# A change to a kernel

A Trainium2 kernel in raw Bass. Each change is traced through the code before it is run; then its result is given, and at the end why.

## The inputs

From the reference program:

~~~python
D_MODEL = 1024
BATCH = 1
SEQ = 512
DEPTH = 1
NSA_HEADS = 8
NSA_KV_HEADS = 2
NSA_HEAD_DIM = 64
NSA_GROUP = NSA_HEADS // NSA_KV_HEADS
NSA_WIDTH = NSA_HEADS * NSA_HEAD_DIM
CMP_BLOCK = 32
CMP_STRIDE = 16
SLC_BLOCK = 64
SLC_TOPK = 16
WINDOW = 512
Q_BLOCK = 128
FORCE_SCORE = 1e4
NEG_INF = -1e30
RWKV_HEADS = 8
RWKV_HEAD_DIM = 64
RWKV_WIDTH = RWKV_HEADS * RWKV_HEAD_DIM
DECAY_RANK = 64
ICLR_RANK = 64
VRES_RANK = 32
GATE_RANK = 128
LNX_EPS = 1e-5 * RWKV_HEAD_DIM
D_FF = 2816
CONV_WIDTH = 3
EPS = 1e-6
NSA_Q_COLS = NSA_WIDTH
NSA_KV_COLS = NSA_KV_HEADS * NSA_HEAD_DIM
NSA_GATE_COLS = NSA_HEADS * 3
RWKV_SPLITS = (RWKV_WIDTH, RWKV_WIDTH, RWKV_WIDTH, DECAY_RANK, ICLR_RANK, GATE_RANK)
RWKV_COLS = sum(RWKV_SPLITS)
MERGE_COLS = 2 * D_MODEL
IN_SPLITS = (NSA_Q_COLS, NSA_KV_COLS, NSA_KV_COLS, NSA_KV_COLS, NSA_KV_COLS, NSA_KV_COLS, NSA_KV_COLS, NSA_GATE_COLS, RWKV_COLS, MERGE_COLS)
IN_COLS = sum(IN_SPLITS)
DEPTH_2 = 2
N_MIXERS = 4
N_MOD = 9
def setup_inputs(seed=0):
    out = dict(first_inputs(seed))
    for name, value in second_inputs(seed + 1).items():
        if name != "x":
            out[name + "_2"] = value
    return out
def setup_inputs(seed=0):
    import zlib
    import numpy as np
    out = dict(_drawn_inputs(seed))
    spreads = {}
    factors = {'qk_gain': 5.349,
     'cmp_pe': 4.624,
     'rwkv_k_k': 5.445,
     'rwkv_ln_b': 8.0,
     'diff_lambda_2': 3.183,
     'diff_subln_g_2': 3.251}
    for name, (base, spread) in spreads.items():
        noise = np.random.default_rng([zlib.crc32(name.encode()), seed]).standard_normal(out[name].shape)
        drawn = base * np.exp(spread * noise) if base else spread * noise
        out[name] = __import__('jax').numpy.asarray(drawn.astype(out[name].dtype))
    for name, factor in factors.items():
        out[name] = (out[name] * factor).astype(out[name].dtype)
    return out
~~~

## The kernel

This version passes the check below. Parts that the changes do not touch are left out, as marked.

~~~python
from contextlib import ExitStack
import numpy as np
import concourse.bass as bass
from concourse import mybir
F32 = mybir.dt.float32
F32R = mybir.dt.float32r
I32 = mybir.dt.int32
ALU = mybir.AluOpType
ACT = mybir.ActivationFunctionType
AX = mybir.AxisListType
P = 128
S = 512
TT = S // P
D = 1024
KD = D // P
FF = 2816
# ... lines 17 to 22 stand in the diff
HD = 64
DIFF_HEADS = 8
NEG = -1e30
DECAY = float(np.exp(-0.5))
# ... lines 27 to 31 left out
PAIRS = 4
# ... lines 33 to 47 left out
NCST = _at
def level_halves():
    return [("a", 0), ("b", 4)]
RW_PE_HEAD = ["w", "a", "kss", "krs", "g", "bonus", "tokA", "tokB", "tokV", "P10", "P11", "P12", "tokK", "P13"]
RW_PE_REST = (["P20", "+w", "+a", "P23", "P21", "P22", "X0a", "X0b", "A1a", "A1b", "+kss", "Y1a", "Y1b", "X1a", "X1b",
# ... lines 53 to 56 left out
RW_ACT_HEAD = ["sw", "a", "kkq", "kstd", "Ep", "En", "Em", "D", "g", "tokA", "tokB", "tokV", "tokK"]
RW_ACT_REST = ["+sw", "+a", "+kkq", "X0a", "X0b", "A1a", "A1b", "+kstd", "X1a", "X1b", "A2a", "A2b", "+Ep", "+En",
# ... lines 59 to 72 left out
RW_PE, RW_ACT, RW_DVE = (pair_steps(RW_PE_HEAD, RW_PE_REST), pair_steps(RW_ACT_HEAD, RW_ACT_REST),
# ... lines 74 to 81 left out
def upto(steps, name):
    return steps.index(name) + 1
class Segment:
    def __init__(self, name, first, tile, shapes, tiles):
        self.name, self.first, self.tile, self.shapes, self.tiles = name, first, tile, shapes, tiles
# ... lines 87 to 99 left out
    for name, shapes, tiles in order:
# ... lines 101 to 103 left out
def build(nc, A, out, first_block=True, second_block=True, dump=None):
    seg = plan_stream(first_block, second_block)
    units = [(s, n) for s in seg.values() for n in range(len(s.shapes))]
    with ExitStack() as ctx:
        def sb(name, shape, dt=F32, on=ctx):
            return on.enter_context(nc.sbuf_tensor(name, shape, dt))
        def sem(name):
            return ctx.enter_context(nc.semaphore(name))
        cst = sb("cst", [P, NCST])
        vec = sb("vec", [P, NVEC])
        eps = sb("eps", [P, 2])
        zero = sb("zero", [P, 1])
        xT = sb("xT", [P, KD, S])
        h_hi = sb("h_hi", [P, KD, S], F32R)
        h_lo = sb("h_lo", [P, KD, S], F32R)
        stage = sb("stage", [P, NSTAGE, SLOT])
# ... lines 120 to 129 stand in the diff
            mod_w = sb("mod_w", [P, 2, D])
            mod_four = sb("mod_four", [P, 4])
            scales = sb("scales", [P, 2, 3, KD])
            gates = sb("gates", [P, 2, 3, KD])
            lam_in = sb("lam_in", [P, 4 * HD])
# ... lines 135 to 142 left out
            orstd = sb("orstd", [P, DIFF_HEADS * TT])
        ident, ones = cst[:, 0:128], cst[:, 128:256]
# ... lines 145 to 147 left out
        psum = ctx.enter_context(nc.psum_tensor("psum", [P, 8, S], F32))
        tables = sem("tables")
        x_in = sem("x_in")
        filled = sem("filled")
        loaded = [sem(f"loaded{n}") for n in range(NSTAGE)]
        hi_done = sem("hi_done")
        lo_done = sem("lo_done")
        unit_done = sem("unit_done")
        x_ready = sem("x_ready")
# ... lines 157 to 164 stand in the diff
        hlo_done = sem("hlo_done")
        silu_done = sem("silu_done")
# ... lines 167 to 177 left out
        padded = sem("padded")
        win_done = sem("win_done")
        diff_done = sem("diff_done")
        diff_hi = sem("diff_hi")
# ... lines 182 to 192 left out
        o_done = sem("o_done")
        osq_done = sem("osq_done")
# ... lines 195 to 201 stand in the diff
        olo_done = sem("olo_done")
        xt_done = sem("xt_done")
        if first_block:
            ns_in, ns2_in, rw_in = sem("ns_in"), sem("ns2_in"), sem("rw_in")
            ns_pe, ns_act, ns_dve = sem("ns_pe"), sem("ns_act"), sem("ns_dve")
            rw_pe, rw_act, rw_dve = sem("rw_pe"), sem("rw_act"), sem("rw_dve")
# ... lines 208 to 217 left out
        def phase(*tensors):
            with ExitStack() as own:
                return [sb(n, shape, dt, own) for n, shape, dt in tensors]
        if first_block:
# ... lines 222 to 253 left out
            rexp_k = norm_t[:, 0].rearrange("p (t n) -> p t n", t=TT)
            rmask = norm_t[:, 1]
            stri = mask8[:, 0:2 * P]
            lmask = mask8[:, 2 * P:].rearrange("p (l n) -> p l n", l=6)
# ... lines 258 to 272 stand in the diff
        y_out, out_tok = phase(("y_out", [P, 2, S], F32), ("out_tok", [P, TT, D], F32))
        def repeat(eng, start, count, body):
            if count == 1:
                body(start)
            elif count > 1:
                with eng.Fori(start, start + count) as i:
                    body(i)
        def fixed(c, i):
            return (c + 4 * i, 0) if isinstance(i, int) else (c, i)
        def shape_of(c):
            s, n = units[c]
            return s.shapes[n]
        def slot(buf, c, kt, cols, ring):
# ... lines 286 to 294 stand in the diff
        last_norm = 8
        if not second_block:
            NORM[8] = 2
        def source(c, i=0):
            s, n = units[c]
            kt, cols = s.shapes[n]
# ... lines 301 to 308 left out
            if s.name == "merge":
                w, at = [("w_merge", n // 4), ("w_merge", 8 + n // 4), ("proj_nsa", n // 4), ("proj_rwkv", n // 4)][n % 4]
# ... lines 311 to 315 left out
        def _(sp):
# ... lines 317 to 322 left out
            def load(c, i=0):
                c, i = fixed(c, i)
                kt, cols = shape_of(c)
# ... lines 326 to 328 left out
            for s in seg.values():
                if s.name == "mix_in":
# ... lines 331 to 339 left out
                    sp.wait_ge(no_done, NSA_HEADS)
                    for dst, src in ((low_up[:], "low_up"), (g_up[:], "g_up"), (rmask, "rmask"),
                                     (AR[:].rearrange("p t a n -> p (t a n)"), "masks")):
                        sp.dma_start(dst, A[src]).then_inc(rw_in, 16)
                    for n in range(14, 25):
                        load(s.first + n)
# ... lines 346 to 358 stand in the diff
            for tt in range(2):
                sp.wait_ge(out_copied, 8)
                sp.dma_start(out.rearrange("(t p) d -> p t d", p=P)[:, 2 * tt:2 * tt + 2, :],
                             out_tok[:, 2 * tt:2 * tt + 2, :]).then_inc(stored, 16)
            sp.wait_ge(stored, 32)
        @block.gpsimd
        def _(pool):
# ... lines 366 to 368 left out
            def mod_load(t):
                for e in range(2):
                    if not (isinstance(t, int) and t == 0):
                        pool.wait_ge(mod_done, t + e - 1)
                    pool.dma_start(mod_w[:, e], A["mod_w"][bass.ds(t + e, 1)].rearrange(
                        "a p n -> (a p) n")).then_inc(mod_in[e], 16)
            if second_block:
# ... lines 376 to 381 stand in the diff
                c, i = fixed(c, i)
                if c >= NU:
                    return
                kt, cols = shape_of(c)
                act.wait_ge(loaded[c % NSTAGE], 16 * (c // NSTAGE + 1 + i))
                if not (isinstance(i, int) and c < 2):
                    act.wait_ge(unit_done, c + 4 * i - 1)
                act.activation(w_hi[:, c % 2, 0:kt * cols], stage[:, c % NSTAGE, 0:kt * cols],
                               ACT.Copy).then_inc(hi_done, 1)
            def square(n_norm, k):
                at = KD * NORM[n_norm] + k
# ... lines 393 to 403 stand in the diff
                    act.wait_ge(t_done, at + 1)
                    act.activation(h_hi[:, k], norm_t[:, k % 2], ACT.Identity, bias=shift(k)).then_inc(hhi_done, 1)
            def up(f):
                s, pairs = seg[f"up{f}"], PAIR[f]
                def body(i):
                    for q in range(2):
# ... lines 410 to 414 left out
                        else:
                            act.wait_ge(unit_done, s.first + 4 * i + 2 * q + 1)
                            act.activation(s_buf[:, q], bank(s.tile + 2 * q), ACT.Silu).then_inc(silu_done, 1)
                        hi(s.first + 2 * q + 3, i)
                        act.wait_ge(hid_done, p + 1)
                        act.activation(hid_hi[:, bass.ds(2 * i + q, 1), :].rearrange("p a n -> p (a n)"), hid[:, q],
                                       ACT.Copy).then_inc(hidhi_done, 1)
                for start, count in UP_RUNS[f]:
                    repeat(act, start, count, body)
# ... lines 424 to 435 stand in the diff
            act.wait_ge(tables, 64 if second_block else 32)
            if second_block:
                act.activation(c_act[:], c_act[:], ACT.Silu).then_inc(c_done, 1)
# ... lines 439 to 446 left out
            if first_block:
# ... lines 448 to 580 left out
                for p in range(PAIRS):
# ... lines 582 to 606 left out
                    rw(p, "vstd", act.activation(kst[:].rearrange("p t c -> p (t c)"), psum[:, 1, 0:8], ACT.Sqrt,
                                                 bias=eps[:, 1:2], scale=1.0 / HD))
# ... lines 609 to 628 left out
            if second_block:
                def shift(layer, which):
                    return lambda k: modv[:, layer, 24 * which + k:24 * which + k + 1]
                root(2)
                act.wait_ge(mod_vec, 1)
                round_h(2, shift(0, 0))
# ... lines 635 to 653 stand in the diff
                down(2, 5)
                root(5)
                act.wait_ge(mod_vec, 2)
                round_h(5, shift(1, 0))
# ... lines 658 to 669 left out
                for m in range(4 * DIFF_HEADS + 2):
                    if m < 4 * DIFF_HEADS:
# ... lines 672 to 674 left out
                        for c in range(2):
                            act.activation(E[:, m % 2, c], psum[:, 2 * (m % 2) + c, :], ACT.Exp,
                                           bias=nmax[:, m % 2, c:c + 1],
                                           accum_out=esum[:, m % 2, c:c + 1]).then_inc(exp_done, 1)
                    if m >= 2:
# ... lines 680 to 684 left out
                        act.activation(PT[:, h % 2, :, j * P:(j + 1) * P],
                                       psum[:, 4 + g % 2, :].rearrange("p (t n) -> p t n", t=TT),
                                       ACT.Copy).then_inc(pt_done, 1)
                for h in range(DIFF_HEADS):
# ... lines 689 to 695 stand in the diff
                for h in range(DIFF_HEADS):
                    act.wait_ge(ot_done, h + 1)
                    act.activation(h_hi[:, h], norm_t[:, h % 2], ACT.Copy).then_inc(ohi_done, 1)
                mixed_out("attn_out", 7)
# ... lines 700 to 704 left out
            for k in range(KD):
                act.wait_ge(xt_done, k + 1)
                act.activation(out_tok[:, :, k * P:(k + 1) * P],
                               psum[:, k % 4, :].rearrange("p (t n) -> p t n", t=TT), ACT.Copy).then_inc(out_copied, 1)
        @block.vector
        def _(dve):
            def lo(c, i=0):
                c, i = fixed(c, i)
                if c >= NU:
                    return
                kt, cols = shape_of(c)
# ... lines 716 to 730 stand in the diff
                            dve.wait_ge(hlo_done, base + k - 1)
                        dve.scalar_tensor_tensor(out=norm_t[:, k % 2], in0=xT[:, k], scalar=scale(k),
                                                 in1=psum[:, 5, :], op0=ALU.mult, op1=ALU.mult).then_inc(t_done, 1)
                    if k >= 1:
                        dve.wait_ge(hhi_done, base + k)
                        dve.scalar_tensor_tensor(out=h_lo[:, k - 1], in0=norm_t[:, (k - 1) % 2], scalar=shift(k - 1),
                                                 in1=h_hi[:, k - 1].bitcast(F32), op0=ALU.add,
                                                 op1=ALU.subtract).then_inc(hlo_done, 1)
            def mod(t, i=0):
                if not second_block or isinstance(i, int) and t + 4 * i >= 2 * MOD_TILES:
                    return
                dve.wait_ge(mod_in[t % 2], 16 * (t // 2 + 1) + 32 * i)
                if isinstance(i, int):
                    dst = modv[:].rearrange("p a b -> p (a b)")[:, t + 4 * i:t + 4 * i + 1]
                else:
                    dst = mod_four[:, (t - MOD_AT["up1"]) % 4:(t - MOD_AT["up1"]) % 4 + 1]
                dve.tensor_tensor_reduce(out=mod_w[:, t % 2], in0=mod_w[:, t % 2], in1=c_act[:], scale=1.0, scalar=0.0,
                                         op0=ALU.mult, op1=ALU.add,
                                         accum_out=dst).then_inc(mod_done, 1)
            def mod_vectors(layer):
# ... lines 751 to 754 left out
                for which in range(3):
                    cols = modv[:, layer, 24 * which:24 * which + 24]
# ... lines 757 to 803 left out
                        dve.tensor_copy(modv[:].rearrange("p a b -> p (a b)")[:, bass.ds(MOD_AT["up1"] + 4 * i, 4)],
                                        mod_four[:]).then_inc(mod_put, 1)
# ... lines 806 to 808 left out
            def add_to_x(s, n, last_unit, gate):
                dve.wait_ge(unit_done, last_unit + 1)
                dve.scalar_tensor_tensor(out=xT[:, n], in0=bank(s.tile + n), scalar=gate(n), in1=xT[:, n],
                                         op0=ALU.mult, op1=ALU.add).then_inc(x_ready, 1)
            def down(f, gate):
# ... lines 814 to 830 stand in the diff
            dve.wait_ge(tables, 64 if second_block else 32)
            if second_block:
                for n in range(2):
                    a = lam_in[:, 2 * n * HD:(2 * n + 1) * HD]
                    dve.tensor_tensor_reduce(out=raw[:, n, 0:HD], in0=a, in1=lam_in[:, (2 * n + 1) * HD:(2 * n + 2) * HD],
                                             scale=1.0, scalar=0.0, op0=ALU.mult, op1=ALU.add,
# ... lines 837 to 1044 left out
                            step("A", dve.scalar_tensor_tensor(out=AR[:, :, 0, :], in0=tiles(tC[:]), scalar=-1.0,
                                                               in1=tiles(tD), op0=ALU.mult, op1=ALU.mult))
# ... lines 1047 to 1121 left out
                    step("yn", dve.scalar_tensor_tensor(out=tC[:], in0=tC[:], scalar=v("ln_w", p), in1=psum[:, 1, :],
                                                        op0=ALU.mult, op1=ALU.mult))
# ... lines 1124 to 1154 left out
            if second_block:
# ... lines 1156 to 1162 left out
                def scale(layer, which):
                    return lambda k: scales[:, layer, which, k:k + 1]
                def shift(layer, which):
                    return lambda k: modv[:, layer, 24 * which + k:24 * which + k + 1]
                def gate(layer, which):
                    return lambda k: gates[:, layer, which, k:k + 1]
                dve.wait_ge(mod_vec, 1)
                norm(2, scale(0, 0), shift(0, 0))
# ... lines 1171 to 1222 stand in the diff
                if first_block:
                    mod_vectors(1)
                dve.wait_ge(mod_vec, 2)
                norm(5, scale(1, 0), shift(1, 0))
# ... lines 1227 to 1232 left out
                for n in range(25):
# ... lines 1234 to 1239 left out
                    if n >= 9:
                        m = n - 1
                        dst = (k_t if m < 16 else q_t)[:, m % 8]
# ... lines 1243 to 1255 left out
                for m in range(M + 3):
# ... lines 1257 to 1274 left out
                    if m >= 6 and (m - 6) % 4 == 0 or m == M + 2:
                        h = (m - 6) // 4
                        dve.wait_ge(pv_done, h + 1)
                        dve.tensor_copy(o_raw[:, h], psum[:, 6, :]).then_inc(o_done, 1)
                dve.wait_ge(ostd_done, 1)
                dve.reciprocal(orstd[:], ostd[:]).then_inc(orstd_done, 1)
                dve.wait_ge(orstd_done, 1)
                for h in range(DIFF_HEADS + 2):
# ... lines 1283 to 1292 stand in the diff
                        if g >= 2:
                            dve.wait_ge(olo_done, g - 1)
                        dve.scalar_tensor_tensor(out=norm_t[:, g % 2], in0=o_raw[:, g], scalar=sub_gain[:, 0:1],
                                                 in1=psum[:, 5 + g % 2, :], op0=ALU.mult,
                                                 op1=ALU.mult).then_inc(ot_done, 1)
                    if h >= 2:
                        g = h - 2
                        dve.wait_ge(ohi_done, g + 1)
                        dve.tensor_tensor(h_lo[:, g], norm_t[:, g % 2], h_hi[:, g].bitcast(F32),
                                          ALU.subtract).then_inc(olo_done, 1)
                mixed_out("attn_out", gate(1, 1))
                norm(7, scale(1, 2), shift(1, 2))
# ... lines 1305 to 1317 stand in the diff
                dve.scalar_tensor_tensor(out=y_out[:, k % 2], in0=xT[:, k], scalar=v("final_g", k),
                                         in1=psum[:, 5, :], op0=ALU.mult, op1=ALU.mult).then_inc(t_done, 1)
        @block.tensor
        def _(pe):
            def product(c, i, k_tiles, acts, tile, start, stop):
                c, i = fixed(c, i)
                kt, cols = shape_of(c)
                pe.wait_ge(lo_done, c + 4 * i + 1)
                wh, wl = slot(w_hi, c, kt, cols, 2), slot(w_lo, c, kt, cols, 2)
                a_hi, a_lo = acts
                dst = bank(tile)[0:cols, :]
                for n, k in enumerate(k_tiles):
                    pe.matmul(dst, wh[:, n], a_hi[:, k], start=start and n == 0, stop=False)
                    pe.matmul(dst, wh[:, n], a_lo[:, k], start=False, stop=False)
                    m = pe.matmul(dst, wl[:, n], a_hi[:, k], start=False, stop=stop and n == kt - 1)
                m.then_inc(unit_done, 1)
# ... lines 1334 to 1374 stand in the diff
                    if n < 4:
                        pe.wait_ge(hid_done, pairs + KF)
                    else:
                        pe.wait_ge(x_ready, KD * NORM[n_norm] + n - 3)
                    for j, (k0, kt) in enumerate(DOWN):
                        pe.wait_ge(hidlo_done, pairs + k0 + kt)
# ... lines 1381 to 1384 left out
            def mixed_out(name, n_norm, operands):
                s = seg[name]
                for n in range(KD):
                    if n >= 4:
                        pe.wait_ge(x_ready, KD * NORM[n_norm] + n - 3)
                    operands(n)
                    if n >= 1:
                        sum_squares(n_norm, n - 1)
                sum_squares(n_norm, KD - 1)
# ... lines 1394 to 1403 left out
            if first_block:
# ... lines 1405 to 1421 left out
                evac = ["q0", "q1", "q2", "q3", "kx", "vx", "ks", "vs", "kw", "vw"]
                for n in range(11):
# ... lines 1424 to 1431 stand in the diff
                made("vw")
                ns("vw", turn(cols_of(5), raw_n[:, 1]))
# ... lines 1434 to 1592 left out
                for p in range(PAIRS):
# ... lines 1594 to 1669 left out
                    for hb in range(2):
                        hd = slice(HD * hb, HD * hb + HD)
                        for t in range(TT):
                            m = 4 * hb + t
                            dst = psum[hd, 7, t * P:(t + 1) * P]
# ... lines 1675 to 1689 left out
                    head(p + 1, "tokK", "P13")
                    made(p, "vrexp")
# ... lines 1692 to 1698 stand in the diff
                        tile = s.tile + 4 * n + j
# ... lines 1700 to 1709 left out
                    product(seg["mix_out"].first + n, 0, range(KD), (y_hi, y_lo), seg["mix_out"].tile + n, True, True)
# ... lines 1711 to 1714 left out
            if second_block:
# ... lines 1716 to 1734 left out
                s = seg["qkv"]
                for n in range(25):
                    if n < 24:
# ... lines 1738 to 1745 stand in the diff
                        pe.wait_ge(raw_done, m + 1)
                        if m >= 10:
                            pe.wait_ge(roped, 3 * (m - 9))
                        elif m >= 2:
# ... lines 1750 to 1789 left out
                weigh(DIFF_HEADS - 1)
# ... lines 1791 to 1806 stand in the diff
                                                          seg["attn_out"].tile + n, True, True))
# ... lines 1808 to 1811 left out
            base = KD * NORM[last_norm]
# ... lines 1813 to 1824 left out
def constants():
# ... lines 1826 to 1834 left out
    cst = np.concatenate([eye, np.ones((P, P), np.float32), pair, perm], axis=1)
    inv = (1.0 / (np.float32(500000.0) ** (np.arange(0, rot, 2, dtype=np.float32) / np.float32(rot)))).astype(np.float32)
    ang = (np.arange(S, dtype=np.float32)[:, None] * inv[None, :]).astype(np.float32)
    rope = np.zeros((P, 2, S), np.float32)
    rope[:, 0] = 1.0
    for h in range(2):
        for s in range(2):
            rows = slice(HD * h + half * s, HD * h + half * (s + 1))
# ... lines 1843 to 1850 stand in the diff
    gain = np.concatenate([x["qk_gain"][0], x["qk_gain"][0]], axis=1)
# ... lines 1852 to 1871 left out
    qkv = units_of(x["diff_w_qkv_2"], KD)
# ... lines 1873 to 1910 left out
    A = {n: nc.dram_tensor(f"in_{n}", a.shape, mybir.dt.from_np(a.dtype), kind="ExternalInput").ap()
         for n, a in arrays.items()}
# ... lines 1913 to 1916 left out
~~~

## The check

Each version is built for the chip and then run in the instruction-level simulator with its race detector on. The run must end, and the outputs must be finite and agree with the reference within bounds. A version can fail by a data race, a semaphore race, a deadlock, NaN or inf, wrong values, a read of memory that it has not written, or a refusal by the build. The simulator fills memory that was never written with NaN and refuses most reads of bytes that still belong to an earlier tile. The race detector takes semaphore waits and drains, with what follows from them, as order. Queue order serves between TensorE's matmuls and transposes, except in the row-tile case below; on another engine it does not order a compute instruction's write after an earlier compute instruction's read, whatever the distance. It also counts as data races, when nothing orders them, two engines on one PSUM bank and 32-partition quadrant, reads included; two matmuls from different row tiles of one tiling mode into one bank and quadrant; and two Pool instructions in which different Q7 cores both read or both write the same 16 partitions, the cores being counted from each operand's start partition. A wait on an engine's compute instruction covers its earlier compute instructions. Most reads of SBUF or PSUM bytes last written under another tensor's name are refused, padding included.

## Change 1, to the kernel above

~~~diff
--- before.py
+++ after.py
@@ -17,6 +17,7 @@
 KF = FF // P
 DOWN = [(0, 8), (8, 7), (15, 7)]
 SLOT = KD * P
+LAG = 3
 NSTAGE = 4
 EPS = 1e-6
 MOD_TILES = 72
@@ -120,10 +121,10 @@
         w_hi = sb("w_hi", [P, 2, SLOT], F32R)
         w_lo = sb("w_lo", [P, 2, SLOT], F32R)
         norm_t = sb("norm_t", [P, 2, S])
-        sq = norm_t
         std = sb("std", [P, TT])
+        warm_out = sb("warm_out", [P, 1])
         rstd = sb("rstd", [P, TT])
-        rdiag = sb("rdiag", [P, 2, TT, P])
+        rexp = sb("rexp", [P, 2, TT, P])
         if second_block:
             modv = sb("modv", [P, 2, 72])
             c_act = sb("c_act", [P, D])
@@ -157,8 +158,9 @@
         sq_done = sem("sq_done")
         ssq_done = sem("ssq_done")
         std_done = sem("std_done")
+        warmed = sem("warmed")
         rstd_done = sem("rstd_done")
-        rdiag_done = sem("rdiag_done")
+        rexp_done = sem("rexp_done")
         rbc_done = sem("rbc_done")
         t_done = sem("t_done")
         hhi_done = sem("hhi_done")
@@ -195,7 +197,7 @@
         ossq_done = sem("ossq_done")
         ostd_done = sem("ostd_done")
         orstd_done = sem("orstd_done")
-        odiag_done = sem("odiag_done")
+        orexp_done = sem("orexp_done")
         obc_done = sem("obc_done")
         ot_done = sem("ot_done")
         ohi_done = sem("ohi_done")
@@ -258,15 +260,16 @@
             o_hi, o_lo, y_hi, y_lo = mixer_phase(
                 ("o_hi", [P, KD, S], F32R), ("o_lo", [P, KD, S], F32R), ("y_hi", [P, KD, S], F32R),
                 ("y_lo", [P, KD, S], F32R))
-            sg = rdiag[:].rearrange("p a t n -> p a (t n)")
+            sg = rexp[:].rearrange("p a t n -> p a (t n)")
             y_t = norm_t[:, 0]
             mixer.close()
         x_tok, = phase(("x_tok", [P, TT, D], F32))
         hid_hi, hid_lo, s_buf, hid, taps = phase(
             ("hid_hi", [P, KF, S], F32R), ("hid_lo", [P, KF, S], F32R),
             ("s_buf", [P, 2, S], F32), ("hid", [P, 2, S], F32), ("taps", [P, 2, S], F32))
-        hp, win, icnt, diff = phase(("hp", [P, 2, S + 16], F32), ("win", [P, 2, 4, S + 16], F32),
-                                    ("icnt", [P, 4, S], F32), ("diff", [P, 2, S], F32))
+        hp, win, icnt, diff, psq = phase(
+            ("hp", [P, 2, 2, S + 16], F32), ("win", [P, 2, 2, S + 16], F32), ("icnt", [P, 4 * 16], F32),
+            ("diff", [P, 2, 2, S], F32), ("psq", [P, 2, S], F32))
         q_t, k_t, v_tok, rope, raw, E, PT, o_raw = phase(
             ("q_t", [P, KD, S], F32), ("k_t", [P, KD, S], F32), ("v_tok", [P, TT, D], F32), ("rope", [P, 2, S], F32),
             ("raw", [P, 2, S], F32), ("E", [P, 2, 2, S], F32), ("PT", [P, 2, TT, S], F32), ("o_raw", [P, DIFF_HEADS, S], F32))
@@ -286,9 +289,11 @@
             return buf[:, c % ring, 0:kt * cols].rearrange("p (k n) -> p k n", k=kt)
         def bank(c):
             return psum[:, c % 4, :]
+        def sq(n_norm, k):
+            return (psq if n_norm == 4 else norm_t)[:, k % 2]
         UP_RUNS = {
             f: [(0, 1), (1, 9), (10, 1)] for f in range(5)}
-        MOD_AT = {"mix_in": 0, "merge": 25, "mix_out": 57, "down0": 65, "up1": 89, "down1": 133}
+        MOD_AT = {"mix_in": 0, "merge": 25, "mix_out": 57, "down0": 64, "up1": 85, "down1": 129}
         PAIR = {f: KF * (f - (0 if first_block else 1)) for f in range(5)}
         NORM = {n: n - (0 if first_block else 2) for n in range(9)}
         ffns = ([0] if first_block else []) + ([1, 2, 3, 4] if second_block else [])
@@ -346,13 +351,13 @@
                 elif s.name.startswith("up"):
                     repeat(sp, 0, KF // 2, lambda i: [load(s.first + j, i) for j in range(4)])
                 else:
-                    if s.name == "pool":
-                        sp.wait_ge(unit_done, s.first)
-                        sp.dma_start(icnt[:], A["icnt"].to_broadcast([P, 4, S])).then_inc(tables, 16)
-                    if s.name == "qkv":
-                        sp.wait_ge(unit_done, s.first)
-                        sp.dma_start(rope[:], A["rope"]).then_inc(tables, 16)
                     for n in range(len(s.shapes)):
+                        if n == NSTAGE and s.name == "pool":
+                            sp.wait_ge(unit_done, s.first)
+                            sp.dma_start(icnt[:], A["icnt"].to_broadcast([P, 4 * 16])).then_inc(tables, 16)
+                        if n == NSTAGE and s.name == "qkv":
+                            sp.wait_ge(unit_done, s.first)
+                            sp.dma_start(rope[:], A["rope"]).then_inc(tables, 16)
                         if s.name == "merge" and n == 2:
                             sp.wait_ge(rw_dve, upto(RW_DVE, ("o", PAIRS - 1)))
                         load(s.first + n)
@@ -376,6 +381,10 @@
                 mod_load(0)
                 with pool.Fori(1, MOD_TILES) as i:
                     mod_load(2 * i)
+                for k in range(KD):
+                    pool.wait_ge(diff_hi, k + 1)
+                    pool.tensor_tensor(h_lo[:, k], diff[:, k // 2 % 2, k % 2], h_hi[:, k].bitcast(F32),
+                                       ALU.subtract).then_inc(hlo_done, 1)
         @block.scalar
         def _(act):
             def hi(c, i=0):
@@ -393,11 +402,19 @@
                 act.wait_ge(x_ready, at + 1)
                 if at >= 2:
                     act.wait_ge(ssq_done, at - 1)
-                act.activation(sq[:, k % 2], xT[:, k], ACT.Square).then_inc(sq_done, 1)
+                act.activation(sq(n_norm, k), xT[:, k], ACT.Square).then_inc(sq_done, 1)
+            def warm(func):
+                if warm_count[0]:
+                    act.wait_ge(warmed, warm_count[0])
+                warm_count[0] += 1
+                act.activation(warm_out[:], eps[:, 0:1], func).then_inc(warmed, 1)
+            warm_count = [0]
             def root(n_norm):
                 at = KD * NORM[n_norm]
                 act.wait_ge(ssq_done, at + KD)
                 act.activation(std[:], psum[:, 4, 0:TT], ACT.Sqrt, bias=eps[:, 0:1], scale=1.0 / D).then_inc(std_done, 1)
+                if n_norm in (1, 2, 4, 5, 7):
+                    warm(ACT.Silu)
             def round_h(n_norm, shift):
                 for k in range(KD):
                     at = KD * NORM[n_norm] + k
@@ -424,12 +441,16 @@
             def down(f, n_norm):
                 s = seg[f"down{f}"]
                 for n in range(KD):
+                    if n == 1:
+                        warm(ACT.Sqrt)
                     for j in range(3):
                         hi(s.first + 3 * n + j + 2)
                     square(n_norm, n)
-            def mixed_out(name, n_norm):
+            def mixed_out(name, n_norm, tiles=range(KD)):
                 s = seg[name]
-                for n in range(KD):
+                for n in tiles:
+                    if n == 0:
+                        warm(ACT.Sqrt)
                     hi(s.first + n + 2)
                     square(n_norm, n)
             act.wait_ge(filled, 2)
@@ -635,19 +656,24 @@
                 up(1)
                 down(1, 3)
                 root(3)
+                def padded_h(g):
+                    for k in (2 * g, 2 * g + 1):
+                        act.wait_ge(t_done, KD * NORM[3] + k + 1)
+                        if g >= 2:
+                            act.wait_ge(diff_done, g - 1)
+                        act.activation(hp[:, g % 2, k % 2, 8:8 + S], norm_t[:, k % 2], ACT.Identity,
+                                       bias=shift(0, 1)(k)).then_inc(hhi_done, 1)
                 act.wait_ge(padded, 4)
-                for k in range(KD):
-                    act.wait_ge(t_done, KD * NORM[3] + k + 1)
-                    if k >= 2:
-                        act.wait_ge(diff_done, k - 1)
-                    act.activation(hp[:, k % 2, 8:8 + S], norm_t[:, k % 2], ACT.Identity,
-                                   bias=shift(0, 1)(k)).then_inc(hhi_done, 1)
-                    if k >= 1:
-                        act.wait_ge(diff_done, k)
-                        act.activation(h_hi[:, k - 1], diff[:, (k - 1) % 2], ACT.Copy).then_inc(diff_hi, 1)
-                act.wait_ge(diff_done, KD)
-                act.activation(h_hi[:, KD - 1], diff[:, (KD - 1) % 2], ACT.Copy).then_inc(diff_hi, 1)
-                mixed_out("pool", 4)
+                padded_h(0)
+                for g in range(4):
+                    if g + 1 < 4:
+                        padded_h(g + 1)
+                    act.wait_ge(diff_done, g + 1)
+                    for k in (2 * g, 2 * g + 1):
+                        act.activation(h_hi[:, k], diff[:, g % 2, k % 2], ACT.Copy).then_inc(diff_hi, 1)
+                    if g >= 1:
+                        mixed_out("pool", 4, (2 * g - 2, 2 * g - 1))
+                mixed_out("pool", 4, (KD - 2, KD - 1))
                 root(4)
                 round_h(4, shift(0, 2))
                 up(2)
@@ -689,7 +715,7 @@
                     act.wait_ge(o_done, h + 1)
                     if h >= 2:
                         act.wait_ge(ossq_done, h - 1)
-                    act.activation(sq[:, h % 2], o_raw[:, h], ACT.Square).then_inc(osq_done, 1)
+                    act.activation(norm_t[:, h % 2], o_raw[:, h], ACT.Square).then_inc(osq_done, 1)
                 act.wait_ge(ossq_done, DIFF_HEADS)
                 act.activation(ostd[:], psum[:, 4, 0:DIFF_HEADS * TT], ACT.Sqrt, bias=eps[:, 0:1],
                                scale=1.0 / P).then_inc(ostd_done, 1)
@@ -716,15 +742,15 @@
                 dve.wait_ge(hi_done, c + 4 * i + 1)
                 dve.tensor_tensor(w_lo[:, c % 2, 0:kt * cols], stage[:, c % NSTAGE, 0:kt * cols],
                                   w_hi[:, c % 2, 0:kt * cols].bitcast(F32), ALU.subtract).then_inc(lo_done, 1)
-            def norm(n_norm, scale, shift, hi_of=None, after=None):
-                base = KD * NORM[n_norm]
+            def spread(n_norm):
                 dve.wait_ge(std_done, NORM[n_norm] + 1)
                 dve.reciprocal(rstd[:], std[:]).then_inc(rstd_done, 1)
                 dve.wait_ge(rstd_done, NORM[n_norm] + 1)
-                for tt in range(TT):
-                    i = dve.tensor_scalar(rdiag[:, 0, tt], ident, rstd[:, tt:tt + 1], None, ALU.mult)
-                i.then_inc(rdiag_done, 1)
+                dve.tensor_copy(rexp[:, 0], rstd[:].unsqueeze(2).to_broadcast([P, TT, P])).then_inc(rexp_done, 1)
                 dve.wait_ge(rbc_done, NORM[n_norm] + 1)
+            def norm(n_norm, scale, shift):
+                base = KD * NORM[n_norm]
+                spread(n_norm)
                 for k in range(KD + 1):
                     if k < KD:
                         if k >= 2:
@@ -814,17 +840,23 @@
                 s = seg[f"down{f}"]
                 for n in range(KD):
                     for j in range(3):
+                        if n == KD - 1 and j == 2:
+                            add_to_x(s, n, s.first + 3 * n + 2, gate)
                         lo(s.first + 3 * n + j + 2)
+                        if s.name in MOD_AT and n < KD - 1:
+                            mod(MOD_AT[s.name] + 3 * n + j)
+                    if n < KD - 1:
+                        add_to_x(s, n, s.first + 3 * n + 2, gate)
+            def mixed_out(name, gate, tiles=range(KD)):
+                s = seg[name]
+                for n in tiles:
+                    if n < KD - 1:
+                        lo(s.first + n + 2)
                         if s.name in MOD_AT:
-                            mod(MOD_AT[s.name] + 3 * n + j)
-                    add_to_x(s, n, s.first + 3 * n + 2, gate)
-            def mixed_out(name, gate):
-                s = seg[name]
-                for n in range(KD):
-                    lo(s.first + n + 2)
-                    if s.name in MOD_AT:
-                        mod(MOD_AT[s.name] + n)
+                            mod(MOD_AT[s.name] + n)
                     add_to_x(s, n, s.first + n, gate)
+                    if n == KD - 1:
+                        lo(s.first + n + 2)
             one = lambda n: ones[:, 0:1]
             def plain(name):
                 return lambda k: v(name, k)
@@ -1171,52 +1203,50 @@
                 up(1)
                 down(1, gate(0, 0))
                 for b in range(2):
-                    dve.memset(hp[:, b, 0:8], 0.0).then_inc(padded, 1)
-                    dve.memset(hp[:, b, 8 + S:16 + S], 0.0).then_inc(padded, 1)
-                dve.wait_ge(std_done, NORM[3] + 1)
-                dve.reciprocal(rstd[:], std[:]).then_inc(rstd_done, 1)
-                dve.wait_ge(rstd_done, NORM[3] + 1)
-                for tt in range(TT):
-                    i = dve.tensor_scalar(rdiag[:, 0, tt], ident, rstd[:, tt:tt + 1], None, ALU.mult)
-                i.then_inc(rdiag_done, 1)
-                dve.wait_ge(rbc_done, NORM[3] + 1)
-                dve.wait_ge(tables, 80)
+                    dve.memset(hp[:, b, :, 0:8], 0.0).then_inc(padded, 1)
+                    dve.memset(hp[:, b, :, 8 + S:16 + S], 0.0).then_inc(padded, 1)
+                spread(3)
                 steps = 0
-                def normed(k):
-                    if k >= 2:
-                        dve.wait_ge(hhi_done, KD * NORM[3] + k - 1)
-                    dve.scalar_tensor_tensor(out=norm_t[:, k % 2], in0=xT[:, k], scalar=scale(0, 1)(k),
-                                             in1=psum[:, 5, :], op0=ALU.mult, op1=ALU.mult).then_inc(t_done, 1)
-                def low(k):
-                    dve.wait_ge(diff_hi, k + 1)
-                    dve.tensor_tensor(h_lo[:, k], diff[:, k % 2], h_hi[:, k].bitcast(F32),
-                                      ALU.subtract).then_inc(hlo_done, 1)
+                def normed(g):
+                    for k in (2 * g, 2 * g + 1):
+                        if k >= 2:
+                            dve.wait_ge(hhi_done, KD * NORM[3] + k - 1)
+                        dve.scalar_tensor_tensor(out=norm_t[:, k % 2], in0=xT[:, k], scalar=scale(0, 1)(k),
+                                                 in1=psum[:, 5, :], op0=ALU.mult, op1=ALU.mult).then_inc(t_done, 1)
                 normed(0)
-                for k in range(KD):
-                    if k + 1 < KD:
-                        normed(k + 1)
-                    dve.wait_ge(hhi_done, KD * NORM[3] + k + 1)
-                    doublings = k // 2 + 1
-                    src, at, end = hp[:, k % 2], 0, S + 16
-                    for d in range(doublings):
+                for g in range(4):
+                    if g + 1 < 4:
+                        normed(g + 1)
+                    dve.wait_ge(hhi_done, KD * NORM[3] + 2 * g + 2)
+                    if g >= 1:
+                        dve.wait_ge(diff_done, g)
+                    src, at, end = hp[:, g % 2], 0, S + 16
+                    for d in range(g + 1):
                         left, right = (1, 0) if d == 0 else (2 ** (d - 1), 2 ** (d - 1))
                         a, b = at + left, end - right
-                        dst = win[:, k % 2, d]
-                        dve.tensor_tensor(dst[:, a:b], src[:, a - left:b - left], src[:, a + right:b + right],
+                        dst = win[:, d % 2]
+                        dve.tensor_tensor(dst[:, :, a:b], src[:, :, a - left:b - left], src[:, :, a + right:b + right],
                                           ALU.add).then_inc(win_done, 1)
                         steps += 1
                         dve.wait_ge(win_done, steps)
                         src, at, end = dst, a, b
-                    dve.tensor_tensor(src[:, 8:8 + S], src[:, 8:8 + S], icnt[:, doublings - 1], ALU.mult)\
-                        .then_inc(win_done, 1)
+                    if g == 0:
+                        dve.wait_ge(tables, 80)
+                    ends = src[:, :, 8:8 + S].rearrange("p e (a b) -> p e a b", b=8)[:, :, 0:S // 8:S // 8 - 1]
+                    for e in range(2):
+                        i = dve.tensor_tensor(ends[:, e], ends[:, e],
+                                              icnt[:, 16 * g:16 * g + 16].rearrange("p (a b) -> p a b", b=8), ALU.mult)
+                    i.then_inc(win_done, 1)
                     steps += 1
                     dve.wait_ge(win_done, steps)
-                    dve.tensor_tensor(diff[:, k % 2], src[:, 8:8 + S], hp[:, k % 2, 8:8 + S],
-                                      ALU.subtract).then_inc(diff_done, 1)
-                    if k >= 1:
-                        low(k - 1)
-                low(KD - 1)
-                mixed_out("pool", gate(0, 1))
+                    if g >= 2:
+                        dve.wait_ge(hlo_done, KD * NORM[3] + 2 * g - 2)
+                    dve.scalar_tensor_tensor(out=diff[:, g % 2], in0=src[:, :, 8:8 + S], scalar=1.0 / (2 << g),
+                                             in1=hp[:, g % 2, :, 8:8 + S], op0=ALU.mult,
+                                             op1=ALU.subtract).then_inc(diff_done, 1)
+                    if g >= 1:
+                        mixed_out("pool", gate(0, 1), (2 * g - 2, 2 * g - 1))
+                mixed_out("pool", gate(0, 1), (KD - 2, KD - 1))
                 norm(4, scale(0, 2), shift(0, 2))
                 up(2)
                 down(2, gate(0, 2))
@@ -1283,10 +1313,8 @@
                     if h < DIFF_HEADS:
                         if h >= 2:
                             dve.wait_ge(obc_done, h - 1)
-                        for tt in range(TT):
-                            i = dve.tensor_scalar(rdiag[:, h % 2, tt], ident, orstd[:, 4 * h + tt:4 * h + tt + 1],
-                                                  None, ALU.mult)
-                        i.then_inc(odiag_done, 1)
+                        dve.tensor_copy(rexp[:, h % 2], orstd[:, 4 * h:4 * h + 4].unsqueeze(2).to_broadcast(
+                            [P, TT, P])).then_inc(orexp_done, 1)
                     if 1 <= h <= DIFF_HEADS:
                         g = h - 1
                         dve.wait_ge(obc_done, g + 1)
@@ -1305,13 +1333,7 @@
                 up(4)
                 down(4, gate(1, 2))
             n_norm = last_norm
-            dve.wait_ge(std_done, NORM[n_norm] + 1)
-            dve.reciprocal(rstd[:], std[:]).then_inc(rstd_done, 1)
-            dve.wait_ge(rstd_done, NORM[n_norm] + 1)
-            for tt in range(TT):
-                i = dve.tensor_scalar(rdiag[:, 0, tt], ident, rstd[:, tt:tt + 1], None, ALU.mult)
-            i.then_inc(rdiag_done, 1)
-            dve.wait_ge(rbc_done, NORM[n_norm] + 1)
+            spread(n_norm)
             for k in range(KD):
                 if k >= 2:
                     dve.wait_ge(xt_done, k - 1)
@@ -1334,41 +1356,46 @@
             def sum_squares(n_norm, k):
                 pe.wait_ge(sq_done, KD * NORM[n_norm] + k + 1)
                 for tt in range(TT):
-                    m = pe.matmul(psum[:, 4, tt:tt + 1], sq[:, k % 2, tt * P:(tt + 1) * P], ones[:, 0:1],
+                    m = pe.matmul(psum[:, 4, tt:tt + 1], sq(n_norm, k)[:, tt * P:(tt + 1) * P], ones[:, 0:1],
                                   start=(k == 0 and tt == 0), stop=(k == KD - 1), skip_group_check=True)
                 m.then_inc(ssq_done, 1)
             def spread_rstd(n_norm):
-                pe.wait_ge(rdiag_done, NORM[n_norm] + 1)
+                pe.wait_ge(rexp_done, NORM[n_norm] + 1)
                 for tt in range(TT):
-                    m = pe.matmul(psum[:, 5, tt * P:(tt + 1) * P], ones, rdiag[:, 0, tt], start=True, stop=True)
+                    m = pe.transpose(psum[:, 5, tt * P:(tt + 1) * P], rexp[:, 0, tt], ident)
                 m.then_inc(rbc_done, 1)
             def up(f, n_norm):
                 s, pairs = seg[f"up{f}"], PAIR[f]
                 def body(i):
                     for j in range(4):
-                        if isinstance(i, int) and i == 0 and j == 0:
-                            pass
-                        elif isinstance(i, int) and i == 0:
-                            pe.wait_ge(hlo_done, KD * (NORM[n_norm] + 1))
                         if not (isinstance(i, int) and i == 0):
                             pe.wait_ge(hid_done, pairs + 2 * i - 1 + j // 2)
-                        if isinstance(i, int) and i == 0 and j == 0:
-                            first_unit(s, n_norm)
+                        if isinstance(i, int) and i == 0 and j < 2:
+                            if j == 0:
+                                first_units(s, n_norm)
                         else:
                             product(s.first + j, i, range(KD), (h_hi, h_lo), s.tile + j, True, True)
                 for start, count in UP_RUNS[f]:
                     repeat(pe, start, count, body)
-            def first_unit(s, n_norm):
-                c = s.first
-                kt, cols = shape_of(c)
-                pe.wait_ge(lo_done, c + 1)
-                wh, wl = slot(w_hi, c, kt, cols, 2), slot(w_lo, c, kt, cols, 2)
-                for k in range(KD):
-                    pe.wait_ge(hlo_done, KD * NORM[n_norm] + k + 1)
-                    pe.matmul(bank(s.tile), wh[:, k], h_hi[:, k], start=k == 0, stop=False)
-                    pe.matmul(bank(s.tile), wh[:, k], h_lo[:, k], start=False, stop=False)
-                    m = pe.matmul(bank(s.tile), wl[:, k], h_hi[:, k], start=False, stop=k == KD - 1)
-                m.then_inc(unit_done, 1)
+            def first_units(s, n_norm):
+                kt, cols = shape_of(s.first)
+                for k in range(KD + LAG):
+                    for e, at in ((0, k), (1, k - LAG)):
+                        if not 0 <= at < KD:
+                            continue
+                        c = s.first + e
+                        if at == 0:
+                            pe.wait_ge(lo_done, c + 1)
+                        if e == 0:
+                            pe.wait_ge(hhi_done, KD * NORM[n_norm] + k + 1)
+                        wh, wl, dst = slot(w_hi, c, kt, cols, 2), slot(w_lo, c, kt, cols, 2), bank(s.tile + e)
+                        pe.matmul(dst, wh[:, at], h_hi[:, at], start=at == 0, stop=False)
+                        pe.matmul(dst, wl[:, at], h_hi[:, at], start=False, stop=False)
+                        if e == 0:
+                            pe.wait_ge(hlo_done, KD * NORM[n_norm] + k + 1)
+                        m = pe.matmul(dst, wh[:, at], h_lo[:, at], start=False, stop=at == KD - 1)
+                        if at == KD - 1:
+                            m.then_inc(unit_done, 1)
             def down(f, n_norm):
                 s, pairs = seg[f"down{f}"], PAIR[f]
                 for n in range(KD):
@@ -1424,8 +1451,8 @@
                     if n >= 4:
                         made(evac[n - 4])
                     if n == 0:
-                        first_unit(s, 0)
-                    else:
+                        first_units(s, 0)
+                    elif n >= 2:
                         product(s.first + n, 0, range(KD), (h_hi, h_lo), s.tile + n, True, True)
                 made("vs")
                 ns("vs", turn(cols_of(4), raw_n[:, 0]))
@@ -1692,7 +1719,7 @@
                     for t in range(TT):
                         last = pe.transpose(psum[:, 1, t * P:(t + 1) * P], X[:, t], ident)
                     rw(p, "vrs", last)
-                pe.wait_ge(rw_dve, upto(RW_DVE, ("o", PAIRS - 1)))
+                pe.wait_ge(rw_dve, upto(RW_DVE, ("yn", PAIRS - 1)))
                 s = seg["merge"]
                 for n in range(KD):
                     for j in range(4):
@@ -1738,8 +1765,8 @@
                         if n >= 4:
                             pe.wait_ge(raw_done, n - 3)
                         if n == 0:
-                            first_unit(s, 6)
-                        else:
+                            first_units(s, 6)
+                        elif n >= 2:
                             product(s.first + n, 0, range(KD), (h_hi, h_lo), s.tile + n, True, True)
                     if n >= 1:
                         m = n - 1
@@ -1791,16 +1818,15 @@
                 for h in range(DIFF_HEADS):
                     pe.wait_ge(osq_done, h + 1)
                     for tt in range(TT):
-                        last = pe.matmul(psum[:, 4, 4 * h + tt:4 * h + tt + 1], sq[:, h % 2, tt * P:(tt + 1) * P],
+                        last = pe.matmul(psum[:, 4, 4 * h + tt:4 * h + tt + 1], norm_t[:, h % 2, tt * P:(tt + 1) * P],
                                          ones[:, 0:1], start=True, stop=True)
                     last.then_inc(ossq_done, 1)
                 for h in range(DIFF_HEADS):
-                    pe.wait_ge(odiag_done, h + 1)
+                    pe.wait_ge(orexp_done, h + 1)
                     if h >= 2:
                         pe.wait_ge(ot_done, h - 1)
                     for tt in range(TT):
-                        last = pe.matmul(psum[:, 5 + h % 2, tt * P:(tt + 1) * P], ones, rdiag[:, h % 2, tt],
-                                         start=True, stop=True)
+                        last = pe.transpose(psum[:, 5 + h % 2, tt * P:(tt + 1) * P], rexp[:, h % 2, tt], ident)
                     last.then_inc(obc_done, 1)
                 pe.wait_ge(olo_done, DIFF_HEADS)
                 mixed_out("attn_out", 7, lambda n: product(seg["attn_out"].first + n, 0, range(KD), (h_hi, h_lo),
@@ -1843,8 +1869,9 @@
             rope[rows, 0] = np.cos(ang).T
             rope[rows, 1] = np.sin(ang).T
     t = np.arange(S)
-    icnt = np.stack([1.0 / (np.minimum(t + w // 2, S) - np.maximum(t - w // 2, 0)) for w in (2, 4, 8, 16)])
-    return cst, rope, icnt.astype(np.float32)[None]
+    icnt = np.stack([w / (np.minimum(t + w // 2, S) - np.maximum(t - w // 2, 0)) for w in (2, 4, 8, 16)])
+    icnt = np.concatenate([icnt[:, 0:8], icnt[:, S - 8:S]], axis=1)
+    return cst, rope, icnt.astype(np.float32).reshape(1, 4 * 16)
 def arrays_of(inputs):
     x = {k: np.asarray(a) for k, a in inputs.items()}
     a = {"x": x["x"][0]}
~~~

### Trace

1. Hunks in order.
 - `LAG = 3`: a constant.
 - `sq` alias dropped; `warm_out` added; `rdiag` becomes `rexp`, same shape; semaphores `warmed`, `rexp_done`, `orexp_done`.
 - `sg` now views `rexp`. The pool phase is reshaped: `hp` [P,2,2,528], `win` [P,2,2,528], `icnt` [P,64], `diff` [P,2,2,512], new `psq` [P,2,512].
 - `sq(n_norm, k)` picks `psq` for norm 4; `MOD_AT` gets new starts 64, 85, 129.
 - SP: `icnt` and `rope` loads move behind four weight loads.
 - Pool: computes `h_lo` of the pool layer, incrementing `hlo_done`.
 - ACT: `warm` calls, `padded_h`, `mixed_out` with a tile list.
 - DVE: `spread`, `down`, `mixed_out`, the pool loop in groups of two tiles, `orexp`.
 - PE: transposes for the rstd spread, `first_units` with two interleaved units, the merge wait on "yn" instead of "o", matching callers.
 - Host: `icnt` holds 16 edge factors per window.

2. Modulation tiles. DVE `mixed_out` skips `mod` at n = 7, so mix_out covers 57..63; down0 covers 21 tiles, 64..84; up1 covers 44, 85..128; down1 covers 129..149, with those from 144 returning. Nothing is skipped or doubled. Is the odd start 85 a problem for `16 * (t // 2 + 1) + 32 * i`? Four tiles per trip add two to t//2, hence 32; 89 was odd too. Layer 0 needs 72 tiles and 85 are issued before norm 2. The wait around `mod_put` is partly left out.

3. Reordered tails. DVE `down` at n=7, j=2 adds to x before `lo(first+25)`. `add_to_x` waits for unit first+23, whose `lo` ran at n=7, j=0. ACT's `hi(first+25)` waits `unit_done` first+24, the same unit. No cycle. In `mixed_out`, n=7 waits for unit 7, whose `lo` ran at n=5; `lo(first+9)` follows. Both next units have their `lo` before `spread` begins.

4. `spread`. The copy writes rexp[p,tt,j] = rstd[p,tt] after `rstd_done`; the transpose gives out[j,p] = rstd[p], the value ones × diagonal gave. Both operands are F32 and the output is F32 PSUM. The previous PE reads of `rexp[:, 0]` are covered by `rbc_done` or `obc_done`. The `orexp` loop keeps its h-1 wait. This closes.

5. `warm`. It reads `eps`, after `act.wait_ge(filled, 2)`; successive writes of `warm_out` are separated by `warmed`. `warm_count` exists before the first call.

6. `first_units`. k=0: unit 0 only, after `lo_done`, `hhi_done` base+1, then `hlo_done` base+1. k=3: unit 1 begins with at=0, waiting `lo_done` c+1. k=7: unit 0 stops and increments; unit 1 is at 4. k=10: unit 1 stops. Does unit 1 read an unwaited h tile? It lags by three, so unit 0's waits cover it. Two open accumulation groups lie in banks s.tile and s.tile+1, so neither clears the other's written-bits; the Trainium skill's PSUM page restricts groups only within one bank and quadrant. For the `up` segments and qkv, bank s.tile+1 was last read by `add_to_x` before the norm's squares, so it is free. The removed full `hlo_done` wait for j ≥ 1 is replaced by unit 0's wait at k=7. ACT's `hi(first+2)` needs unit 0 only, so two units in flight do not block each other.

7. Memory under the pool phase. The new total is 8448+8448+256+8192+4096 = 29440 bytes, below the former 33408, all inside the old `hid_hi` range of 45056 bytes. `hp` memsets follow `add_to_x` of down1's last unit; `icnt` waits `unit_done` s.first; `psq` is written after x_ready. All follow PE's last read of `hid_hi`. `rope` still waits for every unit before qkv.

8. Pool loop arithmetic. g=0: d=0 writes columns 1..527 of `win[0]` from `hp`. g=3: d=1 writes 2..526, d=2 4..524, d=3 8..520, alternating slots; every read is inside what the former step wrote. `ends` takes blocks 0 and 63 of 64, shape [P,2,8] per e, matching `icnt` viewed the same way. The factor w/count is 1 at t=8 and at t=504, so only the edges need it; `1.0 / (2 << g)` gives 1/2..1/16. Both edge multiplies precede the counted wait. Values agree with the old form.

9. Pool loop order. DVE normed(1) waits hhi 25 and 26, given by `padded_h(0)`. g=1: normed(2) waits 27 and 28, from `padded_h(1)`, which has no `diff_done` wait. `padded_h(2)` overwrites `hp[0]` after `diff_done` 1. diff(2) overwrites `diff[0]` after `hlo_done` 26, so Pool has read tiles 0 and 1; Pool waited `diff_hi`, so ACT has read them too. g=3 waits 28 likewise.

10. Is `hlo_done` now a semaphore with two incrementers in disorder? DVE's 24 precede `std_done` for norm 3, hence Pool's 25..32. Norm 4's DVE increments follow the `std_done` that depends on every pool unit. Provided those units wait for `h_lo`, the order is complete. Pool's operands are SBUF at partition 0, and its last mod load waits only for `mod` work finished in down1.

11. Interleaved `mixed_out`. At g=1 DVE waits for pool units 0 and 1 before diff(3) exists. ACT by then has copied h_hi 0..3, and Pool makes h_lo 0..3. `hi(first+2)` waits unit 0; `square(4,2)` waits `ssq_done` 33, issued by PE after unit 1; `square(4,3)` waits 34, after unit 2. This runs if PE's pool operands wait per group; a wait for all eight `hlo_done` would deadlock. That code is left out. `operands(n)` is called per tile and windows belong to pairs of tiles, which fits per-group waits, but the printed lines do not decide it.

12. Squares meanwhile go to `psq`, so `norm_t` is free for `normed`; PE reads the same `sq(4, k)`. Bank 4 restarts only after root(3) read it, since `sq_done` for norm 4 follows on ACT. `add_to_x` on x tiles 0 and 1 follows their normed read through unit_done.

13. Merge. PE now starts after ("yn", 3). Bank 1, which yn reads, is released. Could proj_rwkv read an unfinished last pair? SP waits for "o" before loading merge unit 2, and PE's unit 2 waits `lo_done`, which follows that load through ACT and DVE. Units 2 and 3 are therefore after "o"; units 0 and 1 use w_merge. Whether a DVE step between yn and "o" reads banks 0 to 3 is left out.

14. Weighing: no fault is found in printed lines. The riskiest new access is Pool's `h_lo` write with the reuse of `diff`, closed by `dve.wait_ge(hlo_done, KD * NORM[3] + 2 * g - 2)` and `pool.wait_ge(diff_hi, k + 1)`. The residual risks are the unseen PE pool operands (a deadlock) and the earlier merge start (a bank race). The forecast is a pass.

Verdict before the run: it passes the check (chance of passing: 75 in 100).

### Result

The version passed the check.

## Why change 1 passed

A near version failed with a data race:

~~~text
RaceCondition: Single-core race (core 0)
WRITE(win) without proper synchronization with prior op READ(win) which is DVE instruction #1440, but this WRITE is only synchronized with DVE instructions through #1439.
Prior Instruction I-5817 : DVE TensorScalarPtr wait:S[win_done]>=2 out=[dt.float32@diff_set:[[2048, 128], [1, 1024]]] in=[dt.float32@win_set+8:[[2112, 128], [528, 2], [1, 512]], 0.5, dt.float32@hp_set+8:[[2112, 128], [528, 2], [1, 512]]] op0=AluOpType.mult reverse0=False op1=AluOpType.subtract reverse1=False apply_transpose=False is_tensor_scalar_addr=False is_scalar_tensor_tensor=True is_tensor_tensor_scan=False negate_second_output=False  update:S[diff_done]++1
[cut]
~~~

From that version to this one:

~~~diff
--- before.py
+++ after.py
@@ -1219,4 +1219,6 @@
                         normed(g + 1)
                     dve.wait_ge(hhi_done, KD * NORM[3] + 2 * g + 2)
+                    if g >= 1:
+                        dve.wait_ge(diff_done, g)
                     src, at, end = hp[:, g % 2], 0, S + 16
                     for d in range(g + 1):
~~~

The easiest place to break is the shared scratch `win`. It no longer has a slot per tile parity: `dst = win[:, d % 2]` makes every group start again in slot 0. Group 0 has one doubling, so its `scalar_tensor_tensor` into `diff` reads slot 0, and group 1's d=0 writes slot 0 next.

`win_done` cannot cover that read: at group 0 it counts 1 for the doubling and 2 for the edge multiply. Neither can `hhi_done` 28: it comes from `padded_h(1)`, which follows `normed(1)`, issued before group 0's subtraction.

The line that holds is `dve.wait_ge(diff_done, g)` under `if g >= 1`. The near version lacks only that. Its message names the pair's earlier side, I-5817: it waits for `win_done` at least 2, reads `win_set+8` with scalar 0.5, writes `diff_set` and increments `diff_done`. That is group 0's subtraction. The unprinted WRITE is likely group 1's first doubling.

Group 2's d=1 also rewrites slot 1, read by group 1's subtraction, and group 3's d=0 rewrites slot 0, read by group 2's. Those two reuses have a second cover: the `mixed_out` that DVE runs in between waits, in `lo`, for a `hi` that ACT issues only after `act.wait_ge(diff_done, g + 1)`. No `mixed_out` stands between groups 0 and 1, so there the added wait alone holds.

The deciding rule is the check's: DVE queue order does not order a write after an earlier read. The message applies it.

On a chip. No chip run of this version is shown, and a pass in the simulator leaves that open.

The trace in hindsight. The forecast was right, but the deciding wait was never examined. Step 8 notes "alternating slots" and tests reads only within a group; step 9 closes the reuse of `hp` and `diff` between groups, but not of `win`. Step 14 names the `h_lo` and `diff` reuse as riskiest, while the near version broke on `win`.

The totals 29440 and 33408, the `hhi_done` and `hlo_done` values and the tile ranges recount correctly.

Step 11 rested on PE's left-out pool operands, and step 13 on left-out DVE steps between "yn" and "o". The pass settles both for the simulator: no deadlock and no bank race arose. Step 2's left-out wait around `mod_put` is settled likewise.

To carry over. When a change makes successive groups on VectorE share scratch slots, find the last reader of each slot in the previous group and check that before the next group's first write stands a wait or an explicit drain from which that reader's completion follows (its own semaphore, or one that comes after it), not only a wait on the counter of the steps that wrote the slot.
